# Output projection phase: staging of w_out, separate loads for merged tiles and x, and a reordered start of the pipeline

A Trainium2 kernel in raw Bass, reviewed for correctness before it was run.

## The reference

~~~python
import jax, jax.numpy as jnp
from jax import lax
import numpy as np
D_MODEL = 1024
BATCH = 1
SEQ = 2048
DEPTH = 1
RMS_EPS = 1e-6
BRANCH_WIDTH = 512
N_BRANCH = 3
A_HEADS = 8
A_HEAD_DIM = 64
A_WIDTH = A_HEADS * A_HEAD_DIM
Q_BLOCK = 128
POOL_WINDOWS = (2, 4, 8, 16)
B_GROUPS = 4
B_GROUP_DIM = 128
B_WIDTH = B_GROUPS * B_GROUP_DIM
C_GROUPS = 4
C_GROUP_DIM = 128
C_WIDTH = C_GROUPS * C_GROUP_DIM
C_CHUNK = 128
OFF_Q = 0
OFF_K = OFF_Q + A_WIDTH
OFF_V = OFF_K + A_WIDTH
OFF_F = OFF_V + A_WIDTH
OFF_P = OFF_F + A_HEADS
OFF_U = OFF_P + B_WIDTH
OFF_SV = OFF_U + C_WIDTH
OFF_G = OFF_SV + C_WIDTH
D_IN = OFF_G + N_BRANCH * D_MODEL
N_EXPERT_GROUPS = 4
EXPERTS_PER_GROUP = 8
N_EXPERTS = N_EXPERT_GROUPS * EXPERTS_PER_GROUP
TOP_K = 2
D_EXPERT = 256
MOE_BLOCK = 256
kernel_name = 'hybrid_fox_pool_sgu_hiermoe'
def rms_norm(x, g):
    xf = x.astype(jnp.float32)
    y = xf * lax.rsqrt(jnp.mean(xf * xf, axis=-1, keepdims=True) + RMS_EPS)
    return (y * g.astype(jnp.float32)).astype(x.dtype)
def forgetting_attention(q, k, v, log_f):
    S = q.shape[2]
    c = jnp.cumsum(log_f, axis=-1)
    scale = A_HEAD_DIM ** -0.5
    outs = []
    for blk in range(S // Q_BLOCK):
        q0 = blk * Q_BLOCK
        q1 = q0 + Q_BLOCK
        qb = q[:, :, q0:q1]
        kb = k[:, :, :q1]
        vb = v[:, :, :q1]
        s = jnp.einsum('bhqd,bhkd->bhqk', qb, kb).astype(jnp.float32) * scale
        s = s + c[:, :, q0:q1, None] - c[:, :, None, :q1]
        mask = (q0 + jnp.arange(Q_BLOCK))[:, None] >= jnp.arange(q1)[None, :]
        s = jnp.where(mask, s, -jnp.inf)
        p = jax.nn.softmax(s, axis=-1)
        outs.append(jnp.einsum('bhqk,bhkd->bhqd', p.astype(vb.dtype), vb))
    return jnp.concatenate(outs, axis=2)
def multiscale_pool(p, w_pool, s_pool):
    B, S, _ = p.shape
    pf = p.astype(jnp.float32)
    cs = jnp.concatenate([jnp.zeros((B, 1, B_WIDTH), jnp.float32), jnp.cumsum(pf, axis=1)], axis=1)
    t = jnp.arange(S)
    outs = []
    for g, w in enumerate(POOL_WINDOWS):
        sl = slice(g * B_GROUP_DIM, (g + 1) * B_GROUP_DIM)
        lo = jnp.maximum(t + 1 - w, 0)
        cnt = jnp.minimum(t + 1, w).astype(jnp.float32)
        win_mean = (cs[:, 1:, sl] - cs[:, lo, sl]) / cnt[None, :, None]
        pooled = (win_mean - pf[:, :, sl]).astype(p.dtype)
        outs.append(jnp.einsum('bsc,cd->bsd', pooled, w_pool[g]))
    return jnp.concatenate(outs, axis=-1) * s_pool
def spatial_gating(z, g_v, w_s, b_s):
    B, S, _ = z.shape
    u = z[..., :C_WIDTH]
    vv = z[..., C_WIDTH:].reshape(B, S // C_CHUNK, C_CHUNK, C_GROUPS, C_GROUP_DIM)
    vv = rms_norm(vv, g_v.reshape(C_GROUPS, C_GROUP_DIM))
    causal = jnp.tril(jnp.ones((C_CHUNK, C_CHUNK), w_s.dtype))
    w_c = w_s * causal
    mixed = jnp.einsum('gts,bnsgc->bntgc', w_c, vv) + b_s.T[None, None, :, :, None]
    return u * mixed.reshape(B, S, C_WIDTH)
def hybrid_mixer(h, w_in, b_fgate, b_gate, g_q, g_k, w_pool, s_pool, g_sgu, w_sgu, b_sgu, w_branch, w_out):
    B, S, _ = h.shape
    z = h @ w_in
    def heads(t):
        return t.reshape(B, S, A_HEADS, A_HEAD_DIM).transpose(0, 2, 1, 3)
    q = rms_norm(heads(z[..., OFF_Q:OFF_K]), g_q)
    k = rms_norm(heads(z[..., OFF_K:OFF_V]), g_k)
    v = heads(z[..., OFF_V:OFF_F])
    log_f = jax.nn.log_sigmoid((z[..., OFF_F:OFF_P] + b_fgate).astype(jnp.float32)).transpose(0, 2, 1)
    y_a = forgetting_attention(q, k, v, log_f).transpose(0, 2, 1, 3).reshape(B, S, A_WIDTH)
    y_b = multiscale_pool(z[..., OFF_P:OFF_U], w_pool, s_pool)
    y_c = spatial_gating(jax.nn.gelu(z[..., OFF_U:OFF_G]), g_sgu, w_sgu, b_sgu)
    gates = jax.nn.sigmoid(z[..., OFF_G:].reshape(B, S, N_BRANCH, D_MODEL) + b_gate)
    merged = (gates[:, :, 0] * (y_a @ w_branch[0])
              + gates[:, :, 1] * (y_b @ w_branch[1])
              + gates[:, :, 2] * (y_c @ w_branch[2]))
    return merged @ w_out
def hierarchical_moe(h, w_rg, b_rg, w_re, b_re, w1, w3, w2):
    B, S, D = h.shape
    N = B * S
    xt = h.reshape(N, D)
    lg = (xt @ w_rg).astype(jnp.float32) + b_rg
    pg = jax.nn.softmax(lg, axis=-1)
    grp = jnp.argmax(lg, axis=-1)
    p_grp = jnp.take_along_axis(pg, grp[:, None], axis=-1)
    le = ((xt @ w_re).astype(jnp.float32) + b_re).reshape(N, N_EXPERT_GROUPS, EXPERTS_PER_GROUP)
    le = jnp.take_along_axis(le, grp[:, None, None], axis=1)[:, 0]
    top_p, top_i = lax.top_k(jax.nn.softmax(le, axis=-1), TOP_K)
    gate = p_grp * (top_p / jnp.sum(top_p, axis=-1, keepdims=True))
    expert = grp[:, None] * EXPERTS_PER_GROUP + top_i
    A = N * TOP_K
    e_flat = expert.reshape(A).astype(jnp.int32)
    g_flat = gate.reshape(A)
    tok_flat = (jnp.arange(A, dtype=jnp.int32) // TOP_K)
    order = jnp.argsort(e_flat)
    e_sorted = e_flat[order]
    counts = jnp.bincount(e_flat, length=N_EXPERTS).astype(jnp.int32)
    start = jnp.cumsum(counts) - counts
    padded = (counts + MOE_BLOCK - 1) // MOE_BLOCK * MOE_BLOCK
    pend = jnp.cumsum(padded)
    pstart = pend - padded
    dest = pstart[e_sorted] + (jnp.arange(A, dtype=jnp.int32) - start[e_sorted])
    n_blocks = -(-(A + N_EXPERTS * (MOE_BLOCK - 1)) // MOE_BLOCK)
    P = n_blocks * MOE_BLOCK
    slot_tok = jnp.full((P,), N, jnp.int32).at[dest].set(tok_flat[order])
    slot_gate = jnp.zeros((P,), g_flat.dtype).at[dest].set(g_flat[order])
    block_start = jnp.arange(n_blocks, dtype=jnp.int32) * MOE_BLOCK
    block_expert = jnp.minimum(jnp.searchsorted(pend, block_start, side='right'), N_EXPERTS - 1)
    x_pad = jnp.concatenate([xt, jnp.zeros((1, D), xt.dtype)], axis=0)
    xs = x_pad[slot_tok].reshape(n_blocks, MOE_BLOCK, D)
    def expert_block(args):
        xb, e = args
        return (jax.nn.silu(xb @ w1[e]) * (xb @ w3[e])) @ w2[e]
    yb = lax.map(expert_block, (xs, block_expert))
    y = yb.reshape(P, D) * slot_gate[:, None].astype(yb.dtype)
    out = jax.ops.segment_sum(y, slot_tok, num_segments=N + 1)[:N]
    return out.reshape(B, S, D)
def setup_inputs(seed: int = 0) -> dict:
    key = jax.random.key(seed)
    ks = jax.random.split(key, 24)
    f32 = jnp.float32
    def nrm(k, shape, fan_in):
        return jax.random.normal(k, shape, f32) * (fan_in ** -0.5)
    def gain(k, shape):
        return 1.0 + 0.02 * jax.random.normal(k, shape, f32)
    return {
        'x': jax.random.normal(ks[0], (BATCH, SEQ, D_MODEL), f32),
        'g_mix': gain(ks[1], (DEPTH, D_MODEL)),
        'w_in': nrm(ks[2], (DEPTH, D_MODEL, D_IN), D_MODEL),
        'b_fgate': jax.random.uniform(ks[3], (DEPTH, A_HEADS), f32, 1.0, 5.0),
        'b_gate': 0.02 * jax.random.normal(ks[4], (DEPTH, N_BRANCH, D_MODEL), f32),
        'g_q': gain(ks[5], (DEPTH, A_HEAD_DIM)),
        'g_k': gain(ks[6], (DEPTH, A_HEAD_DIM)),
        'w_pool': nrm(ks[7], (DEPTH, B_GROUPS, B_GROUP_DIM, B_GROUP_DIM), B_GROUP_DIM),
        's_pool': gain(ks[8], (DEPTH, B_WIDTH)),
        'g_sgu': gain(ks[9], (DEPTH, C_WIDTH)),
        'w_sgu': nrm(ks[10], (DEPTH, C_GROUPS, C_CHUNK, C_CHUNK), C_CHUNK),
        'b_sgu': gain(ks[11], (DEPTH, C_GROUPS, C_CHUNK)),
        'w_branch': nrm(ks[12], (DEPTH, N_BRANCH, BRANCH_WIDTH, D_MODEL), BRANCH_WIDTH),
        'w_out': nrm(ks[13], (DEPTH, D_MODEL, D_MODEL), D_MODEL),
        'g_ffn': gain(ks[14], (DEPTH, D_MODEL)),
        'w_rg': nrm(ks[15], (DEPTH, D_MODEL, N_EXPERT_GROUPS), D_MODEL),
        'b_rg': 0.01 * jax.random.normal(ks[16], (DEPTH, N_EXPERT_GROUPS), f32),
        'w_re': nrm(ks[17], (DEPTH, D_MODEL, N_EXPERTS), D_MODEL),
        'b_re': 0.01 * jax.random.normal(ks[18], (DEPTH, N_EXPERTS), f32),
        'w1': nrm(ks[19], (DEPTH, N_EXPERTS, D_MODEL, D_EXPERT), D_MODEL),
        'w3': nrm(ks[20], (DEPTH, N_EXPERTS, D_MODEL, D_EXPERT), D_MODEL),
        'w2': nrm(ks[21], (DEPTH, N_EXPERTS, D_EXPERT, D_MODEL), D_EXPERT),
    }
def reference(x, g_mix, w_in, b_fgate, b_gate, g_q, g_k, w_pool, s_pool, g_sgu, w_sgu, b_sgu,
              w_branch, w_out, g_ffn, w_rg, b_rg, w_re, b_re, w1, w3, w2):
    for l in range(DEPTH):
        h = rms_norm(x, g_mix[l])
        x = x + hybrid_mixer(h, w_in[l], b_fgate[l], b_gate[l], g_q[l], g_k[l], w_pool[l], s_pool[l],
                             g_sgu[l], w_sgu[l], b_sgu[l], w_branch[l], w_out[l])
        h = rms_norm(x, g_ffn[l])
        x = x + hierarchical_moe(h, w_rg[l], b_rg[l], w_re[l], b_re[l], w1[l], w3[l], w2[l])
    return x
_drawn_inputs = setup_inputs
def setup_inputs(seed=0):
    import zlib
    import numpy as np
    out = dict(_drawn_inputs(seed))
    spreads = {}
    factors = {'b_gate': 4.178,
     'g_q': 8.0,
     'g_k': 8.0,
     's_pool': 13.511,
     'g_sgu': 24.88,
     'b_sgu': 17.294,
     'b_rg': 33.595,
     'b_re': 20.592,
     'g_ffn': 4.711}
    for name, (base, spread) in spreads.items():
        noise = np.random.default_rng([zlib.crc32(name.encode()), seed]).standard_normal(out[name].shape)
        drawn = base * np.exp(spread * noise) if base else spread * noise
        out[name] = __import__('jax').numpy.asarray(drawn.astype(out[name].dtype))
    for name, factor in factors.items():
        out[name] = (out[name] * factor).astype(out[name].dtype)
    return out
~~~

## The kernel before

This version passed the check below.

Parts that the change does not touch are left out, as marked.

~~~python
from contextlib import ExitStack
import concourse.bass as bass
from concourse import mybir
F32 = mybir.dt.float32
F32R = mybir.dt.float32r
I32 = mybir.dt.int32
U32 = mybir.dt.uint32
ALU = mybir.AluOpType
ACT = mybir.ActivationFunctionType
AX = mybir.AxisListType
P = 128
S, D = 2048, 1024
NT = S // P
KD = D // P
CH = 512
NCH = S // CH
TPC = CH // P
EPS = 1e-6
HEADS, HD = 8, 64
GROUPS = 4
WINDOWS = (2, 4, 8, 16)
HALO = 16
OFF_F, OFF_P, OFF_U, OFF_SV, OFF_G = 1536, 1544, 2056, 2568, 3080
QK_TILES, V_TILES, GATE_TILES = 8, 4, 24
T_F, T_QK = 0, 1
T_V = T_QK + QK_TILES
T_P = T_V + V_TILES
T_SU = T_P + GROUPS
T_G = T_SU + 2 * GROUPS
T_END = T_G + GATE_TILES
# ... lines 31 to 41 left out
def build_constants(nc, ident, head_ones, ones_col):
    with nc.semaphore("const_zeroed") as zeroed, nc.semaphore("const_made") as made, \
            nc.semaphore("const_cleared") as cleared, nc.Block() as block:
# ... lines 45 to 60 left out
def projection_weights(nc, ctx):
    def sb(name, dt=F32):
        return [ctx.enter_context(nc.sbuf_tensor(f"p1_{name}{i}", [P, KD, P], dt)) for i in range(2)]
    def sem(name):
        return ctx.enter_context(nc.semaphore("p1_" + name))
# ... lines 66 to 75 left out
def norm_and_transpose(nc, x, gain, ident, ones_col, w_in, weights, hT_hi, hT_lo):
    used = []
    with ExitStack() as ctx:
        def sb(name, shape, dt=F32):
            return ctx.enter_context(nc.sbuf_tensor(name, shape, dt))
        def sem(name):
            used.append(ctx.enter_context(nc.semaphore(name)))
            return used[-1]
        XB = 4
# ... lines 85 to 91 left out
        ps = ctx.enter_context(nc.psum_tensor("p0_turned", [P, 4, 4, P], F32))
# ... lines 93 to 171 left out
def project(nc, hT_hi, hT_lo, ident, head_ones, ones_col, weights, w_in, b_fgate, b_gate, g_q, g_k, w_pool, s_pool, g_sgu, w_sgu,
            b_sgu, scratch):
    used = []
    with ExitStack() as ctx:
        def sb(name, shape, dt=F32):
            return ctx.enter_context(nc.sbuf_tensor("p1_" + name, shape, dt))
        def sem(name):
            used.append(ctx.enter_context(nc.semaphore("p1_" + name)))
# ... lines 180 to 208 left out
        main = [ctx.enter_context(nc.psum_tensor(f"p1_main{i}", [P, CH], F32)) for i in range(NCH)]
        aux = [ctx.enter_context(nc.psum_tensor(f"p1_aux{i}", [P, CH], F32)) for i in range(4)]
# ... lines 211 to 435 left out
        def _(act):
# ... lines 437 to 485 left out
            def v_high(k):
# ... lines 487 to 491 left out
                else:
                    act.wait_ge(v_stored[c % 2], 16 * (k // 2))
                nc.scalar.copy(out_v[c % 2][:, :, :, 0, :], aux[c % 2][:, :].rearrange("p (n h d) -> p n h d", n=TPC, h=2)).then_inc(v_hi, 1)
            for k in range(V_TILES * NCH + 1):
                if k < V_TILES * NCH:
# ... lines 497 to 499 left out
            def p_copy(k):
# ... lines 501 to 504 left out
                else:
                    act.wait_ge(pooled_done, k - 1)
                    act.wait_ge(halo_done, k)
                nc.scalar.copy(work[c % 2][:, HALO:HALO + CH], main[c][:, :]).then_inc(bank_free[c], 1)
            def yb_scale(k):
                g, c = divmod(k, NCH)
# ... lines 511 to 521 left out
            def su_pair(g):
                t = g * 2 + T_SU
                for s in range(NCH + 1):
# ... lines 525 to 531 left out
                    if s >= 1:
                        c = s - 1
                        act.wait_ge(sv_turned, g * NCH + s)
                        if c == 0 and not isinstance(g, int):
                            act.wait_ge(mixed, g * NCH)
                        nc.scalar.copy(long_a[:, c * CH:(c + 1) * CH], aux[c % 2][:, :]).then_inc(sv_copied, 1)
                act.wait_ge(sv_summed, g * NCH + NCH)
                nc.scalar.activation(square_roots[:, :], square_sums[:, :], ACT.Sqrt, bias=eps[:, 0:1], scale=1.0 / P).then_inc(sv_rooted, 1)
# ... lines 540 to 567 left out
        def _(dve):
            dve.wait_ge(params_loaded, 16 * 11)
            dve.wait_ge(consts, 7)
            for c in range(NCH):
# ... lines 572 to 576 left out
                dve.wait_ge(bank_free[c], 1)
                dve.tensor_tensor(mag, low, mag, ALU.subtract).then_inc(f_chain, 1)
                dve.wait_ge(f_chain, 6 * c + 4)
                dve.tensor_tensor(low, low, mag, ALU.subtract).then_inc(f_chain, 1)
                dve.wait_ge(f_chain, 6 * c + 5)
                dve.tensor_tensor_scan(cum_chunk[c % 2], ones8, low,
# ... lines 583 to 588 left out
                dve.wait_ge(cum_high, c + 1)
                dve.tensor_tensor(cum_parts[c % 2][:, 1, :], cum_chunk[c % 2], cum_parts[c % 2][:, 0, :], ALU.subtract).then_inc(cum_split, 1)
            dve.wait_ge(turned_w, 1)
            dve.tensor_copy(sgu_wT[:, :, :], aux[3][:, :].rearrange("p (g t) -> p g t", g=GROUPS)).then_inc(sgu_w_ready, 1)
# ... lines 593 to 604 left out
            def low_part(u, c, i):
                k = i * (2 * NCH) + (u * NCH + c)
                dve.wait_ge(hi_done, k + 1)
                if not (isinstance(k, int) and k < 2):
                    dve.wait_ge(lo_stored[c % 2], (k - (c % 2)) * 8)
                dve.tensor_tensor(out_b[c % 2], gates[c % 2][:, :], out_a[c % 2], ALU.subtract).then_inc(lo_done, 1)
            def qk_gain_of(tile):
                return qk_gain8[:, bass.ds(tile, 1)]
# ... lines 613 to 625 left out
            for k in range(V_TILES * NCH):
                c = k % NCH
                dve.wait_ge(v_hi, k + 1)
                dve.tensor_tensor(out_v[c % 2][:, :, :, 1, :], aux[c % 2][:, :].rearrange("p (n h d) -> p n h d", n=TPC, h=2),
                                  out_v[c % 2][:, :, :, 0, :], ALU.subtract).then_inc(v_lo, 1)
            steps = 0
            E_ = HALO + CH
            for k in range(GROUPS * NCH):
# ... lines 634 to 653 left out
                if c == 0:
                    dve.tensor_tensor(work[2 + b][:, HALO:2 * HALO], src[:, HALO:2 * HALO], pool_inverse[:, g, :], ALU.mult).then_inc(sum_step, 1)
                    steps += 1
                    dve.wait_ge(sum_step, steps)
                    dve.tensor_tensor(pooled[:, 0:HALO], work[2 + b][:, HALO:2 * HALO], p[:, HALO:2 * HALO], ALU.subtract).then_inc(sum_step, 1)
                    steps += 1
                    dve.wait_ge(sum_step, steps)
                lo = HALO if c == 0 else 0
                dve.scalar_tensor_tensor(out=pooled[:, lo:CH], in0=src[:, HALO + lo:E_], scalar=1.0 / w, in1=p[:, HALO + lo:E_],
                                         op0=ALU.mult, op1=ALU.subtract).then_inc(pooled_done, 1)
            def su_pair(g):
                for c in range(NCH):
# ... lines 666 to 715 left out
def attend(nc, ident, scratch, spent=()):
    PER_HEAD = sum(groups_of(i) for i in range(NT))
    RING = 4
    AHEAD_Q = 2
    Y_TILES = HEADS * HD // P
    DEPTH = 2
    with ExitStack() as ctx:
        def sb(name, shape, dt=F32):
            return ctx.enter_context(nc.sbuf_tensor("at_" + name, shape, dt))
        def sem(name):
            return ctx.enter_context(nc.semaphore("at_" + name))
# ... lines 727 to 744 left out
        s_ps = [ctx.enter_context(nc.psum_tensor(f"at_s{b}", [P, CH], F32)) for b in range(2)]
        t_ps = [ctx.enter_context(nc.psum_tensor(f"at_t{b}", [P, 4, P], F32)) for b in range(4)]
        o_ps = [ctx.enter_context(nc.psum_tensor(f"at_o{b}", [P, CH], F32)) for b in range(2)]
# ... lines 748 to 750 left out
        KV_INC = 16 * 4
# ... lines 752 to 773 left out
        def _(sp):
            def load_q(h, c):
# ... lines 776 to 779 left out
                rows = bass.ds(h * HD, HD)
                sp.dma_start(q_high[0:HD, cols].bitcast(F32), scratch["q_rows"][0][rows, cols]).then_inc(q_loaded[c], 16)
                sp.dma_start(q_high[HD:P, cols].bitcast(F32), scratch["q_rows"][0][rows, cols]).then_inc(q_loaded[c], 16)
                sp.dma_start(q_low[0:HD, cols].bitcast(F32), scratch["q_rows"][1][rows, cols]).then_inc(q_loaded[c], 16)
            def load_k(h):
                b = h % 2
# ... lines 786 to 822 left out
        def _(pe):
            def score(h, s, j):
# ... lines 825 to 844 left out
                m.then_inc(scored, 1)
            def turn(h, s, j):
                i = tiles[s]
                n = first[s] + j
# ... lines 849 to 911 left out
        def _(act):
            def exponent(h, s):
                i = tiles[s]
                act.wait_ge(moved, h * PER_HEAD + (first[s] + groups_of(i)))
                if not (isinstance(h, int) and h == 0 and s < 2):
                    before = first[s - 2] + groups_of(tiles[s - 2]) if s >= 2 else first[s - 2 + NT] + groups_of(tiles[s - 2 + NT]) - PER_HEAD
                    act.wait_ge(turned, h * PER_HEAD + before)
                    act.wait_ge(y_done, h * NT + (s - 3)) if (s >= 4 or not isinstance(h, int) or h > 0) else None
                width = (i + 1) * P
                nc.scalar.activation(probs[s % 2][:, 0:width], scores[s % RING][:, 0:width], ACT.Exp,
                                     bias=least[:, s % RING, groups_of(i) - 1:groups_of(i)], scale=-1.0,
                                     accum_out=row_sum[:, s % 4:s % 4 + 1]).then_inc(exped, 1)
            def high_part(h, s, j):
# ... lines 925 to 928 left out
                count = min(4, tiles[s] + 1 - 4 * j)
                nc.scalar.copy(turned_hi[n % 4][:, 0:count, :], t_ps[n % 4][:, 0:count, :]).then_inc(high, 1)
            def head(h, last):
                for s in range(NT):
# ... lines 933 to 944 left out
            for n in range(1, Y_TILES * NCH, 2):
                f, c = divmod(n, NCH)
                act.wait_ge(y_turned, n + 1)
                nc.scalar.copy(scores[f][:, c * CH:(c + 1) * CH], t_ps[n % 4][:, :, :].rearrange("p a b -> p (a b)")).then_inc(yT_copied[1], 1)
        @block.vector
        def _(dve):
            dve.wait_ge(consts, 3)
            dve.tensor_copy(mask[:, :], mask_f[:, :]).then_inc(ones_set, 1)
            dve.tensor_copy(ident_r[:, :], ident[:, :]).then_inc(ones_set, 1)
            dve.tensor_copy(q_low[HD:HD + 2, :], ones_f[HD:HD + 2, :]).then_inc(ones_set, 1)
            dve.memset(least[:, :, :], 0.0).then_inc(ones_set, 1)
# ... lines 956 to 967 left out
            def low_part(h, s, j):
# ... lines 969 to 971 left out
                dve.tensor_tensor(turned_lo[n % 4][:, 0:count, :], t_ps[n % 4][:, 0:count, :], turned_hi[n % 4][:, 0:count, :],
                                  ALU.subtract).then_inc(low, 1)
            def finish_a(h, s):
                dve.reciprocal(row_inv[:, s % 2:s % 2 + 1], row_sum[:, s % 4:s % 4 + 1]).then_inc(inverted, 1)
            def finish_b(h, s):
                dve.wait_ge(weighed, h * PER_HEAD + (first[s] + groups_of(tiles[s])))
                dve.wait_ge(inverted, h * NT + (s + 1))
                dve.tensor_scalar(y_part[:, s % 2, :], o_ps[s % 2][:, 0:HD], row_inv[:, s % 2:s % 2 + 1], None, ALU.mult).then_inc(half, 1)
            def finish_c(h, s):
                dve.wait_ge(half, h * NT + (s + 1))
# ... lines 982 to 1018 left out
BR_K = 4
N_BR = 3
def merge(nc, ones_col, w_branch, scratch):
    YT = N_BR * BR_K
    NF = KD
    with ExitStack() as ctx:
        def sb(name, shape, dt=F32):
            return ctx.enter_context(nc.sbuf_tensor("me_" + name, shape, dt))
        def sem(name):
            return ctx.enter_context(nc.semaphore("me_" + name))
# ... lines 1029 to 1036 left out
        ps = [ctx.enter_context(nc.psum_tensor(f"me_ps{i}", [P, CH], F32)) for i in range(2 * N_BR)]
# ... lines 1038 to 1048 left out
        def _(sp):
            def load_y(c, b):
                if c == 3:
                    sp.wait_ge(product, (NF - 1) * 2 * N_BR + N_BR)
                k = slice(b * BR_K, (b + 1) * BR_K)
                sp.dma_start(y_lo[c % 3][:, k, :].bitcast(F32), y_view[:, k, c * CH:(c + 1) * CH]).then_inc(y_loaded[c][b], 16)
            def load_w(half, f, b):
                t = f + half * NF
                if not (isinstance(t, int) and t < 2):
                    sp.wait_ge(w_split, t - 1)
                sp.dma_start(raw[b][:, :, :], w_view[:, :, bass.ds(f * P, P)]).then_inc(w_loaded[b], 16)
            def load_gates(half, f, c):
                n = (f + half * NF) * 2 + c
# ... lines 1062 to 1109 left out
        def _(pool):
            def split(b, t):
                if isinstance(t, int):
                    pool.wait_ge(w_loaded[b], 16 * (t // 2 + 1))
                else:
                    pool.wait_ge(w_loaded[b], t * 8 + (16 - 8 * b))
                if not (isinstance(t, int) and t < 2):
                    pool.wait_ge(product, (t - 1) * (2 * N_BR))
                pool.tensor_tensor(w_hi[b][:, :, :], raw[b][:, :, :], ones_col[:, 0:1, None].broadcast_to(list(raw[b].shape)), ALU.mult).then_inc(w_split_hi, 1)
                pool.wait_ge(w_split_hi, t + 1)
                pool.tensor_tensor(w_lo[b][:, :, :], raw[b][:, :, :], w_hi[b][:, :, :], ALU.subtract).then_inc(w_split, 1)
            split(0, 0)
            split(1, 1)
# ... lines 1123 to 1126 left out
        def _(pe):
            def features(half, i):
                for u in range(2):
                    t = i * 2 + (half * NF + u)
                    for c in range(2):
                        slot = (2 * half + c) % 3
                        for b in range(N_BR):
# ... lines 1134 to 1143 left out
                            for k in range(b * BR_K, (b + 1) * BR_K):
                                for w, y in ((w_hi, y_hi), (w_hi, y_lo), (w_lo, y_hi)):
                                    m = nc.tensor.matmul(ps[c * N_BR + b][:, :], w[u][:, k, :], y[slot][:, k, :], start=(q == 0), stop=(q == 3 * BR_K - 1))
                                    q += 1
                            m.then_inc(product, 1)
            features(0, 0)
            with pe.Fori(1, NF // 2) as i:
# ... lines 1151 to 1158 left out
        def _(act):
            for c in range(NCH):
                for b in range(N_BR):
                    act.wait_ge(y_loaded[c][b], 16)
                    nc.scalar.copy(part_of(y_hi, c, b), part_of(y_lo, c, b).bitcast(F32)).then_inc(y_high, 1)
        @block.vector
        def _(dve):
            def low(c, b):
                dve.wait_ge(y_high, branch(c, b) + 1)
                dve.tensor_tensor(part_of(y_lo, c, b), part_of(y_lo, c, b).bitcast(F32), part_of(y_hi, c, b), ALU.subtract).then_inc(y_low, 1)
            def gate_and_add(t, c):
                for b in range(N_BR):
                    n = t * (2 * N_BR) + (c * N_BR + b)
                    dve.wait_ge(product, n + 1)
                    if b == 0:
                        dve.wait_ge(g_loaded[c], t * 16 + 16)
# ... lines 1175 to 1204 left out
N_GROUP, PER_GROUP = 4, 8
N_EXP = N_GROUP * PER_GROUP
N_LOGIT = N_GROUP + N_EXP
FE = 256
FK = FE // P
LOADED = 3
TOP = 2
BLOCKS = (S * TOP) // P + N_EXP
AHEAD = 4
TABLE = BLOCKS + AHEAD
PAD = 16384
def project_out(nc, ones_col, staging, x, w_out, g_ffn, w_rg, b_rg, w_re, b_re, ident, logits, scratch):
    with ExitStack() as ctx:
        def sb(name, shape, dt=F32):
            return ctx.enter_context(nc.sbuf_tensor("po_" + name, shape, dt))
        def sem(name):
            return ctx.enter_context(nc.semaphore("po_" + name))
        w_raw = [staging[:, b, 0, :] for b in range(2)]
        w_hi, w_lo = sb("w_hi", [P, KD, D], F32R), sb("w_lo", [P, KD, D], F32R)
        m_raw = [sb(f"m_raw{b}", [P, KD, P]) for b in range(2)]
        m_hi = [sb(f"m_hi{b}", [P, KD, P], F32R) for b in range(2)]
        m_lo = [sb(f"m_lo{b}", [P, KD, P], F32R) for b in range(2)]
        xt = [sb(f"x{b}", [P, D]) for b in range(2)]
        x2 = [sb(f"x2{b}", [P, D]) for b in range(2)]
# ... lines 1229 to 1234 left out
        sums, rms, rstd = sb("sums", [P, 2]), sb("rms", [P, 2]), sb("rstd", [P, 2])
        eps = sb("eps", [P, 1])
        o_ps = [[ctx.enter_context(nc.psum_tensor(f"po_o{b}{j}", [P, CH], F32)) for j in range(2)] for b in range(2)]
        t_ps = [ctx.enter_context(nc.psum_tensor(f"po_t{j}", [P, 4, P], F32)) for j in range(2)]
        r_ps = [ctx.enter_context(nc.psum_tensor(f"po_r{b}", [P, CH], F32)) for b in range(2)]
        params, eps_set = sem("params"), sem("eps_set")
        w_loaded = [sem(f"w_loaded{b}") for b in range(2)]
        m_loaded = [sem(f"m_loaded{b}") for b in range(2)]
        x2_stored = [sem(f"x2_stored{b}") for b in range(2)]
        h2_stored = [sem(f"h2_stored{b}") for b in range(2)]
        w_high, w_low, m_high, m_low = sem("w_high"), sem("w_low"), sem("m_high"), sem("m_low")
        product, x2_half, squared, rooted, inverted, h2_done = (sem("product"), sem("x2_half"), sem("squared"), sem("rooted"),
                                                                sem("inverted"), sem("h2_done"))
        turned, copied, routed, logged = sem("turned"), sem("copied"), sem("routed"), sem("logged")
        block = ctx.enter_context(nc.Block())
        m_view = scratch["merged"].rearrange("f p s -> p f s")
        def rows(ap, i):
            return ap[bass.ds(i * P, P), :]
        @block.sync
        def _(sp):
            def load_tile(i, b):
                if not isinstance(i, int) or i >= 2:
                    sp.wait_ge(x2_half, i * 2 - 2)
                    sp.wait_ge(m_low, i - 1)
                sp.dma_start(m_raw[b][:, :, :], m_view[:, :, bass.ds(i * P, P)]).then_inc(m_loaded[b], 16)
                sp.dma_start(xt[b][:, :], rows(x, i)).then_inc(m_loaded[b], 16)
            def store_tile(i, b):
                sp.wait_ge(x2_half, i * 2 + 2)
                sp.dma_start(rows(scratch["x2"], i), x2[b][:, :]).then_inc(x2_stored[b], 16)
                sp.wait_ge(h2_done, i + 1)
                sp.dma_start(rows(scratch["h2"], i), h2[b][:, :]).then_inc(h2_stored[b], 16)
            load_tile(0, 0)
            for k in range(KD):
                if k >= 2:
                    sp.wait_ge(w_low, k - 1)
                sp.dma_start(w_raw[k % 2][:, :], w_out[0, k * P:(k + 1) * P, :]).then_inc(w_loaded[k % 2], 16)
            with nc.allow_non_contiguous_dma("small parameters"):
                sp.dma_start(gain[:, :], g_ffn.rearrange("o d -> (o d)").partition_broadcast(P)).then_inc(params, 16)
                sp.dma_start(b_route[:, 0:N_GROUP], b_rg.rearrange("o d -> (o d)").partition_broadcast(P)).then_inc(params, 16)
                sp.dma_start(b_route[:, N_GROUP:N_LOGIT], b_re.rearrange("o d -> (o d)").partition_broadcast(P)).then_inc(params, 16)
                sp.dma_start(w_route[:, :, 0:N_GROUP], w_rg.rearrange("o (k p) n -> p (o k) n", p=P)).then_inc(params, 16)
                sp.dma_start(w_route[:, :, N_GROUP:N_LOGIT], w_re.rearrange("o (k p) n -> p (o k) n", p=P)).then_inc(params, 16)
            load_tile(1, 1)
            with sp.Fori(0, NT // 2 - 1) as i:
                for b in range(2):
                    store_tile(i * 2 + b, b)
                    load_tile(i * 2 + (b + 2), b)
            for b in range(2):
                store_tile(NT - 2 + b, b)
            for b in range(2):
                sp.wait_ge(x2_stored[b], 16 * NT // 2)
                sp.wait_ge(h2_stored[b], 16 * NT // 2)
        @block.gpsimd
        def _(pool):
            pool.memset(eps[:, :], EPS).then_inc(eps_set, 1)
            def split(i, b):
                if isinstance(i, int):
                    pool.wait_ge(m_loaded[b], 32 * (i // 2 + 1))
                else:
                    pool.wait_ge(m_loaded[b], i * 16 + (32 - 16 * b))
                if not isinstance(i, int) or i >= 2:
                    pool.wait_ge(product, i * 2 - 2)
                pool.tensor_tensor(m_hi[b][:, :, :], m_raw[b][:, :, :], ones_col[:, 0:1, None].broadcast_to([P, KD, P]), ALU.mult).then_inc(m_high, 1)
                pool.wait_ge(m_high, i + 1)
                pool.tensor_tensor(m_lo[b][:, :, :], m_raw[b][:, :, :], m_hi[b][:, :, :], ALU.subtract).then_inc(m_low, 1)
            split(0, 0)
            split(1, 1)
            with pool.Fori(1, NT // 2) as i:
                split(i * 2, 0)
                split(i * 2 + 1, 1)
        @block.tensor
        def _(pe):
            def out_product(i, b, j):
                if j == 0:
                    pe.wait_ge(m_low, i + 1)
                    if not isinstance(i, int) or i >= 2:
                        pe.wait_ge(x2_half, i * 2 - 2)
                cols = slice(j * CH, (j + 1) * CH)
                n = 0
                for k in range(KD):
                    if isinstance(i, int) and i == 0 and j == 0:
                        pe.wait_ge(w_low, k + 1)
                    for m, w in ((m_hi, w_hi), (m_hi, w_lo), (m_lo, w_hi)):
                        q = nc.tensor.matmul(o_ps[b][j][:, :], m[b][:, k, :], w[:, k, cols], start=(n == 0), stop=(n == 3 * KD - 1))
                        n += 1
                q.then_inc(product, 1)
            def turn(i, b):
                pe.wait_ge(h2_done, i + 1)
                for j in range(2):
# ... lines 1324 to 1328 left out
                    m.then_inc(turned, 1)
            def route_product(i, b):
                pe.wait_ge(copied, i * 2 + 2)
                if not isinstance(i, int) or i >= 2:
                    pe.wait_ge(logged, i - 1)
                for k in range(KD):
                    m = nc.tensor.matmul(r_ps[b][:, 0:N_LOGIT], h2T[b][:, k, :], w_route[:, k, :], start=(k == 0), stop=(k == KD - 1))
                m.then_inc(routed, 1)
            out_product(0, 0, 0)
            out_product(0, 0, 1)
            out_product(1, 1, 0)
            turn(0, 0)
            out_product(1, 1, 1)
            pe.wait_ge(params, 80)
            route_product(0, 0)
            with pe.Fori(1, NT // 2) as i:
                for b in range(2):
                    out_product(i * 2 + b, b, 0)
                    turn(i * 2 + (b - 1), 1 - b)
                    out_product(i * 2 + b, b, 1)
                    route_product(i * 2 + (b - 1), 1 - b)
            turn(NT - 1, 1)
            route_product(NT - 1, 1)
        @block.scalar
        def _(act):
            for k in range(KD):
                act.wait_ge(w_loaded[k % 2], 16 * (k // 2 + 1))
                nc.scalar.copy(w_hi[:, k, :], w_raw[k % 2][:, :]).then_inc(w_high, 1)
            act.wait_ge(eps_set, 1)
            def root(i, b):
                act.wait_ge(x2_half, i * 2 + 2)
                if not (isinstance(i, int) and i == 0):
                    act.wait_ge(rooted, i)
                nc.scalar.activation(squares[:, :], x2[b][:, :], ACT.Square, accum_out=sums[:, b:b + 1]).then_inc(squared, 1)
# ... lines 1363 to 1366 left out
            def copy_turned(i, b):
                for j in range(2):
                    act.wait_ge(turned, i * 2 + (j + 1))
                    if not isinstance(i, int) or i >= 2:
                        act.wait_ge(routed, i - 1)
                    nc.scalar.copy(h2T[b][:, 4 * j:4 * j + 4, :], t_ps[j][:, :, :]).then_inc(copied, 1)
            root(0, 0)
            copy_turned(0, 0)
            root(1, 1)
            with act.Fori(1, NT // 2) as i:
                for b in range(2):
                    copy_turned(i * 2 + (b - 1), 1 - b)
                    root(i * 2 + b, b)
            copy_turned(NT - 1, 1)
        @block.vector
        def _(dve):
            for k in range(KD):
                dve.wait_ge(w_high, k + 1)
                dve.tensor_tensor(w_lo[:, k, :], w_raw[k % 2][:, :], w_hi[:, k, :], ALU.subtract).then_inc(w_low, 1)
            dve.wait_ge(params, 80)
            def residual(i, b):
                for j in range(2):
                    dve.wait_ge(product, i * 2 + (j + 1))
                    if j == 0:
                        if isinstance(i, int):
                            dve.wait_ge(m_loaded[b], 32 * (i // 2 + 1))
                        else:
                            dve.wait_ge(m_loaded[b], i * 16 + (32 - 16 * b))
                        if isinstance(i, int) and i < 2:
                            pass
                        elif isinstance(i, int):
                            dve.wait_ge(x2_stored[b], 16 * (i // 2))
                        else:
                            dve.wait_ge(x2_stored[b], i * 8 - 8 * b)
                    cols = slice(j * CH, (j + 1) * CH)
                    dve.tensor_tensor(x2[b][:, cols], o_ps[b][j][:, :], xt[b][:, cols], ALU.add).then_inc(x2_half, 1)
                dve.wait_ge(rooted, i + 1)
                dve.reciprocal(rstd[:, b:b + 1], rms[:, b:b + 1]).then_inc(inverted, 1)
# ... lines 1405 to 1410 left out
            def log(i, b):
                dve.wait_ge(routed, i + 1)
                dve.tensor_tensor(logits[:, bass.ds(i, 1), :].rearrange("p a n -> p (a n)"), r_ps[b][:, 0:N_LOGIT], b_route[:, :], ALU.add).then_inc(logged, 1)
            residual(0, 0)
            residual(1, 1)
# ... lines 1416 to 1422 left out
def expert_weights(nc, ctx):
    def sb(name, shape):
        return ctx.enter_context(nc.sbuf_tensor("ex_" + name, shape, F32))
    return {"in": sb("raw_in", [P, LOADED, KD, 2 * FE]), "out": sb("raw_out", [P, LOADED, FK, D]),
            "loaded": [ctx.enter_context(nc.semaphore(f"ex_w_loaded{b}")) for b in range(2)]}
# ... lines 1428 to 1444 left out
def route(nc, logits, gates, slots, plan, w1, w3, w2, weights):
    with ExitStack() as ctx:
        def sb(name, shape, dt=F32):
            return ctx.enter_context(nc.sbuf_tensor("ro_" + name, shape, dt))
        def sem(name):
            return ctx.enter_context(nc.semaphore("ro_" + name))
# ... lines 1451 to 1477 left out
        MULTIPLES = -(-(N_EXP + 2) // LOADED)
# ... lines 1479 to 1482 left out
        ps_before = ctx.enter_context(nc.psum_tensor("ro_ps_before", [P, NT, N_EXP], F32))
        ps_total = ctx.enter_context(nc.psum_tensor("ro_ps_total", [P, NT, N_EXP], F32))
        ps_slot = ctx.enter_context(nc.psum_tensor("ro_ps_slot", [P, CH], F32))
# ... lines 1486 to 1529 left out
        def _(dve):
# ... lines 1531 to 1538 left out
            step(dve.tensor_reduce(g_max[:, :, :], lg, AX.X, ALU.max))
            dve.tensor_tensor(g_rel[:, :, :], lg, g_max[:, :, :].broadcast_to([P, NT, N_GROUP]), ALU.subtract).then_inc(asked, 1)
            dve.wait_ge(asked, 1)
            step(dve.tensor_scalar(g_cand[:, :, :], g_rel[:, :, :], 0.0, -64.0, ALU.is_ge, ALU.mult))
# ... lines 1543 to 1566 left out
            dve.tensor_tensor(both_r[:, :].rearrange("p (t e) -> p t e", t=NT), onehot[0][:, :, :], onehot[1][:, :, :], ALU.add).then_inc(hot, 1)
            dve.tensor_tensor(ratio[:, :, :], best[1][:, :, :], best[0][:, :, :], ALU.subtract).then_inc(asked, 1)
            dve.wait_ge(exped, 2)
            step(dve.tensor_reduce(g_sum[:, :, :], g_exp[:, :, :], AX.X, ALU.add))
# ... lines 1571 to 1637 left out
def experts(nc, w1, w3, w2, weights, ident, slots, plan, scratch):
    with ExitStack() as ctx:
        def sb(name, shape, dt=F32):
            return ctx.enter_context(nc.sbuf_tensor("ex_" + name, shape, dt))
        def sem(name):
            return ctx.enter_context(nc.semaphore("ex_" + name))
# ... lines 1644 to 1657 left out
        x_ps = [ctx.enter_context(nc.psum_tensor(f"ex_ps_x{j}", [P, 4, P], F32)) for j in range(2)]
        h_ps = [ctx.enter_context(nc.psum_tensor(f"ex_ps_h{b}", [P, 2 * FE], F32)) for b in range(2)]
        i_ps = ctx.enter_context(nc.psum_tensor("ex_ps_i", [P, 4, P], F32))
        y_ps = [ctx.enter_context(nc.psum_tensor(f"ex_ps_y{j}", [P, CH], F32)) for j in range(2)]
# ... lines 1662 to 1670 left out
        LOADS = 3 * 16
# ... lines 1672 to 1694 left out
        def _(pool):
# ... lines 1696 to 1703 left out
            def out_low_part(b, u):
                wait_pair(pool, w_loaded, b, u, LOADS)
                r = buffer_of(pool, b)
                pool.wait_ge(out_high, b + 1)
                pool.tensor_tensor(out_lo[u][:, :, :], raw_out[:, bass.ds(r, 1), :, :].rearrange("p a k n -> p (a k) n"),
                                   out_hi[u][:, :, :], ALU.subtract).then_inc(out_low, 1)
            def store_rows(b, u):
                if not isinstance(b, int) or b >= 2:
# ... lines 1712 to 1812 left out
        def _(act):
            def in_high_part(b, u):
                wait_pair(act, w_loaded, b, u, LOADS)
                r = buffer_of(act, b)
                if not isinstance(b, int) or b >= 2:
                    act.wait_ge(inner_done, b - 1)
                for k in range(KD):
                    nc.scalar.copy(in_hi[u][:, k, :], raw_in[:, bass.ds(r, 1), k, :].rearrange("p a n -> p (a n)")).then_inc(in_high, 1)
                return r
            def out_high_part(b, u, r):
                if not isinstance(b, int) or b >= 2:
                    act.wait_ge(y_product, b * 2 - 2)
                nc.scalar.copy(out_hi[u][:, :, :], raw_out[:, bass.ds(r, 1), :, :].rearrange("p a k n -> p (a k) n")).then_inc(out_high, 1)
            def x_high_part(b, u):
                for j in range(2):
                    act.wait_ge(x_turned, b * 2 + (j + 1))
                    if not isinstance(b, int) or b >= 2:
                        act.wait_ge(inner_done, b - 1)
                    nc.scalar.copy(xT_hi[u][:, 4 * j:4 * j + 4, :], x_ps[j][:, :, :]).then_inc(x_high, 1)
            def silu(b, u):
                act.wait_ge(inner_done, b + 1)
# ... lines 1834 to 1836 left out
            def i_high_part(b, u):
                act.wait_ge(i_turned, b + 1)
                if not isinstance(b, int) or b >= 2:
                    act.wait_ge(y_product, b * 2 - 2)
                nc.scalar.copy(iT_hi[u][:, :, :], i_ps[:, 0:FK, :]).then_inc(i_high, 1)
            def step(b, u, last):
                if not last:
# ... lines 1844 to 1864 left out
        def _(dve):
            def in_low_part(b, u):
                r = buffer_of(dve, b)
                for k in range(KD):
                    dve.wait_ge(in_high, b * KD + (k + 1))
                    dve.tensor_tensor(in_lo[u][:, k, :], raw_in[:, bass.ds(r, 1), k, :].rearrange("p a n -> p (a n)"), in_hi[u][:, k, :],
                                      ALU.subtract).then_inc(in_low, 1)
            def x_low_part(b, u):
                for j in range(2):
                    dve.wait_ge(x_high, b * 2 + (j + 1))
                    dve.tensor_tensor(xT_lo[u][:, 4 * j:4 * j + 4, :], x_ps[j][:, :, :], xT_hi[u][:, 4 * j:4 * j + 4, :], ALU.subtract).then_inc(x_low, 1)
            def set_inner(b, u):
                dve.wait_ge(silu_done, b + 1)
                dve.tensor_tensor(inner[:, :], inner[:, :], h_ps[u][:, FE:2 * FE], ALU.mult).then_inc(inner_set, 1)
            def i_low_part(b, u):
                dve.wait_ge(i_high, b + 1)
                dve.tensor_tensor(iT_lo[u][:, :, :], i_ps[:, 0:FK, :], iT_hi[u][:, :, :], ALU.subtract).then_inc(i_low, 1)
            def copy_y(b, u):
                for j in range(2):
# ... lines 1884 to 1909 left out
def combine(nc, gates, out, scratch):
    RING = 4
    with ExitStack() as ctx:
        def sb(name, shape, dt=F32):
            return ctx.enter_context(nc.sbuf_tensor("co_" + name, shape, dt))
        def sem(name):
            return ctx.enter_context(nc.semaphore("co_" + name))
# ... lines 1917 to 1924 left out
        def _(sp):
            for t in range(NT):
                b, rows = t % RING, slice(t * P, (t + 1) * P)
                if t >= RING:
                    sp.wait_ge(stored[b], 16 * (t // RING))
                sp.dma_start(x2[b][:, :], scratch["x2"][rows, :]).then_inc(loaded[b], 16)
                sp.dma_start(y[b][:, :, :], y_view[rows, :, :]).then_inc(loaded[b], 16)
        @block.vector
        def _(dve):
# ... lines 1934 to 1949 left out
def hybrid_layer(nc, x, g_mix, w_in, b_fgate, b_gate, g_q, g_k, w_pool, s_pool, g_sgu, w_sgu, b_sgu, w_branch, w_out,
                 g_ffn, w_rg, b_rg, w_re, b_re, w1, w3, w2, out):
    x, out = x.rearrange("o s d -> (o s) d"), out.rearrange("o s d -> (o s) d")
    def dram(name, shape):
        return nc.dram_tensor(name, shape, F32, kind="Internal").ap()
# ... lines 1955 to 1970 left out
    with nc.sbuf_tensor("ident", [P, P], F32) as ident, nc.sbuf_tensor("ones_col", [P, 1], F32) as ones_col:
        with nc.sbuf_tensor("head_ones", [P, P], F32) as head_ones, nc.sbuf_tensor("hT_hi", [P, KD, S], F32R) as hT_hi, \
                nc.sbuf_tensor("hT_lo", [P, KD, S], F32R) as hT_lo, ExitStack() as ctx:
# ... lines 1974 to 1978 left out
        attend(nc, ident, scratch, spent)
        merge(nc, ones_col, w_branch, scratch)
        with nc.sbuf_tensor("gates", [P, NT, TOP], F32) as gates, nc.sbuf_tensor("slots", [P, 2, TABLE], I32) as slots, \
                nc.sbuf_tensor("plan", [P, 4, TABLE], I32) as plan, ExitStack() as ctx:
            weights = expert_weights(nc, ctx)
            with nc.sbuf_tensor("logits", [P, NT, N_LOGIT], F32) as logits:
                project_out(nc, ones_col, weights["out"], x, w_out, g_ffn, w_rg, b_rg, w_re, b_re, ident, logits, scratch)
                route(nc, logits, gates, slots, plan, w1, w3, w2, weights)
            experts(nc, w1, w3, w2, weights, ident, slots, plan, scratch)
            combine(nc, gates, out, scratch)
_INS = ["x", "g_mix", "w_in", "b_fgate", "b_gate", "g_q", "g_k", "w_pool", "s_pool", "g_sgu", "w_sgu", "b_sgu",
        "w_branch", "w_out", "g_ffn", "w_rg", "b_rg", "w_re", "b_re", "w1", "w3", "w2"]
_OUTS = [((1, S, D), "float32")]
def kernel(**inputs):
# ... lines 1993 to 1998 left out
    for name in _INS:
        a = _np.ascontiguousarray(inputs[name])
        arrays[f"in_{name}_dram"] = a
        args.append(nc.dram_tensor(f"in_{name}_dram", a.shape, _mybir.dt.from_np(a.dtype), kind="ExternalInput").ap())
    for i, (shape, dtype) in enumerate(_OUTS):
        dt = _mybir.dt.from_np(_np.dtype(dtype))
        args.append(nc.dram_tensor(f"out_{i}_dram", shape, dt, kind="ExternalOutput").ap())
# ... lines 2006 to 2010 left out
~~~

## The change

The change lets the output projection start sooner. All eight row blocks of `w_out` get their own place in the still idle expert input-weight buffer and their own semaphore, so their loads no longer wait for one another. Loads of merged tiles are separated from loads of `x` and run two tiles further ahead. The first two tiles are multiplied together while the weight blocks arrive, which fills four PSUM accumulators, and the later products, transposes and routing products are rearranged around that longer prologue.

~~~diff
--- before.py
+++ after.py
@@ -1218,9 +1218,10 @@
         def sb(name, shape, dt=F32):
             return ctx.enter_context(nc.sbuf_tensor("po_" + name, shape, dt))
         def sem(name):
             return ctx.enter_context(nc.semaphore("po_" + name))
-        w_raw = [staging[:, b, 0, :] for b in range(2)]
+        w_raw = [staging[:, k * D // (KD * CH), (k * D // CH) % KD:(k * D // CH) % KD + D // CH, :].rearrange("p a n -> p (a n)")
+                 for k in range(KD)]
         w_hi, w_lo = sb("w_hi", [P, KD, D], F32R), sb("w_lo", [P, KD, D], F32R)
         m_raw = [sb(f"m_raw{b}", [P, KD, P]) for b in range(2)]
         m_hi = [sb(f"m_hi{b}", [P, KD, P], F32R) for b in range(2)]
         m_lo = [sb(f"m_lo{b}", [P, KD, P], F32R) for b in range(2)]
@@ -1237,10 +1238,11 @@
         o_ps = [[ctx.enter_context(nc.psum_tensor(f"po_o{b}{j}", [P, CH], F32)) for j in range(2)] for b in range(2)]
         t_ps = [ctx.enter_context(nc.psum_tensor(f"po_t{j}", [P, 4, P], F32)) for j in range(2)]
         r_ps = [ctx.enter_context(nc.psum_tensor(f"po_r{b}", [P, CH], F32)) for b in range(2)]
         params, eps_set = sem("params"), sem("eps_set")
-        w_loaded = [sem(f"w_loaded{b}") for b in range(2)]
+        w_loaded = [sem(f"w_loaded{k}") for k in range(KD)]
         m_loaded = [sem(f"m_loaded{b}") for b in range(2)]
+        x_loaded = [sem(f"x_loaded{b}") for b in range(2)]
         x2_stored = [sem(f"x2_stored{b}") for b in range(2)]
         h2_stored = [sem(f"h2_stored{b}") for b in range(2)]
         w_high, w_low, m_high, m_low = sem("w_high"), sem("w_low"), sem("m_high"), sem("m_low")
         product, x2_half, squared, rooted, inverted, h2_done = (sem("product"), sem("x2_half"), sem("squared"), sem("rooted"),
@@ -1251,35 +1253,44 @@
         def rows(ap, i):
             return ap[bass.ds(i * P, P), :]
         @block.sync
         def _(sp):
-            def load_tile(i, b):
+            def load_merged(i, b):
+                if not isinstance(i, int) or i >= 2:
+                    sp.wait_ge(m_low, i - 1)
+                sp.dma_start(m_raw[b][:, :, :], m_view[:, :, bass.ds(i * P, P)]).then_inc(m_loaded[b], 16)
+            def load_x(i, b):
                 if not isinstance(i, int) or i >= 2:
                     sp.wait_ge(x2_half, i * 2 - 2)
-                    sp.wait_ge(m_low, i - 1)
-                sp.dma_start(m_raw[b][:, :, :], m_view[:, :, bass.ds(i * P, P)]).then_inc(m_loaded[b], 16)
-                sp.dma_start(xt[b][:, :], rows(x, i)).then_inc(m_loaded[b], 16)
+                sp.dma_start(xt[b][:, :], rows(x, i)).then_inc(x_loaded[b], 16)
             def store_tile(i, b):
                 sp.wait_ge(x2_half, i * 2 + 2)
                 sp.dma_start(rows(scratch["x2"], i), x2[b][:, :]).then_inc(x2_stored[b], 16)
                 sp.wait_ge(h2_done, i + 1)
                 sp.dma_start(rows(scratch["h2"], i), h2[b][:, :]).then_inc(h2_stored[b], 16)
-            load_tile(0, 0)
+            load_merged(0, 0)
             for k in range(KD):
-                if k >= 2:
-                    sp.wait_ge(w_low, k - 1)
-                sp.dma_start(w_raw[k % 2][:, :], w_out[0, k * P:(k + 1) * P, :]).then_inc(w_loaded[k % 2], 16)
+                sp.dma_start(w_raw[k], w_out[0, k * P:(k + 1) * P, :]).then_inc(w_loaded[k], 16)
+                if k == 0:
+                    load_merged(1, 1)
+            load_merged(2, 0)
+            load_x(0, 0)
+            load_merged(3, 1)
+            load_x(1, 1)
             with nc.allow_non_contiguous_dma("small parameters"):
                 sp.dma_start(gain[:, :], g_ffn.rearrange("o d -> (o d)").partition_broadcast(P)).then_inc(params, 16)
                 sp.dma_start(b_route[:, 0:N_GROUP], b_rg.rearrange("o d -> (o d)").partition_broadcast(P)).then_inc(params, 16)
                 sp.dma_start(b_route[:, N_GROUP:N_LOGIT], b_re.rearrange("o d -> (o d)").partition_broadcast(P)).then_inc(params, 16)
                 sp.dma_start(w_route[:, :, 0:N_GROUP], w_rg.rearrange("o (k p) n -> p (o k) n", p=P)).then_inc(params, 16)
                 sp.dma_start(w_route[:, :, N_GROUP:N_LOGIT], w_re.rearrange("o (k p) n -> p (o k) n", p=P)).then_inc(params, 16)
-            load_tile(1, 1)
-            with sp.Fori(0, NT // 2 - 1) as i:
+            with sp.Fori(0, NT // 2 - 2) as i:
                 for b in range(2):
+                    load_merged(i * 2 + (b + 4), b)
                     store_tile(i * 2 + b, b)
-                    load_tile(i * 2 + (b + 2), b)
+                    load_x(i * 2 + (b + 2), b)
+            for b in range(2):
+                store_tile(NT - 4 + b, b)
+                load_x(NT - 2 + b, b)
             for b in range(2):
                 store_tile(NT - 2 + b, b)
             for b in range(2):
                 sp.wait_ge(x2_stored[b], 16 * NT // 2)
@@ -1288,11 +1299,11 @@
         def _(pool):
             pool.memset(eps[:, :], EPS).then_inc(eps_set, 1)
             def split(i, b):
                 if isinstance(i, int):
-                    pool.wait_ge(m_loaded[b], 32 * (i // 2 + 1))
+                    pool.wait_ge(m_loaded[b], 16 * (i // 2 + 1))
                 else:
-                    pool.wait_ge(m_loaded[b], i * 16 + (32 - 16 * b))
+                    pool.wait_ge(m_loaded[b], i * 8 + (16 - 8 * b))
                 if not isinstance(i, int) or i >= 2:
                     pool.wait_ge(product, i * 2 - 2)
                 pool.tensor_tensor(m_hi[b][:, :, :], m_raw[b][:, :, :], ones_col[:, 0:1, None].broadcast_to([P, KD, P]), ALU.mult).then_inc(m_high, 1)
                 pool.wait_ge(m_high, i + 1)
@@ -1303,18 +1314,27 @@
                 split(i * 2, 0)
                 split(i * 2 + 1, 1)
         @block.tensor
         def _(pe):
+            def first_products():
+                for k in range(KD):
+                    pe.wait_ge(w_low, k + 1)
+                    for i in range(2):
+                        if k == 0:
+                            pe.wait_ge(m_low, i + 1)
+                        for j in range(2):
+                            for n, (m, w) in enumerate(((m_hi, w_hi), (m_hi, w_lo), (m_lo, w_hi))):
+                                q = nc.tensor.matmul(o_ps[i][j][:, :], m[i][:, k, :], w[:, k, j * CH:(j + 1) * CH],
+                                                     start=(k == 0 and n == 0), stop=(k == KD - 1 and n == 2))
+                            if k == KD - 1:
+                                q.then_inc(product, 1)
             def out_product(i, b, j):
                 if j == 0:
                     pe.wait_ge(m_low, i + 1)
-                    if not isinstance(i, int) or i >= 2:
-                        pe.wait_ge(x2_half, i * 2 - 2)
+                    pe.wait_ge(x2_half, i * 2 - 2)
                 cols = slice(j * CH, (j + 1) * CH)
                 n = 0
                 for k in range(KD):
-                    if isinstance(i, int) and i == 0 and j == 0:
-                        pe.wait_ge(w_low, k + 1)
                     for m, w in ((m_hi, w_hi), (m_hi, w_lo), (m_lo, w_hi)):
                         q = nc.tensor.matmul(o_ps[b][j][:, :], m[b][:, k, :], w[:, k, cols], start=(n == 0), stop=(n == 3 * KD - 1))
                         n += 1
                 q.then_inc(product, 1)
@@ -1333,16 +1353,21 @@
                     pe.wait_ge(logged, i - 1)
                 for k in range(KD):
                     m = nc.tensor.matmul(r_ps[b][:, 0:N_LOGIT], h2T[b][:, k, :], w_route[:, k, :], start=(k == 0), stop=(k == KD - 1))
                 m.then_inc(routed, 1)
-            out_product(0, 0, 0)
-            out_product(0, 0, 1)
-            out_product(1, 1, 0)
+            first_products()
+            out_product(2, 0, 0)
             turn(0, 0)
-            out_product(1, 1, 1)
+            out_product(2, 0, 1)
             pe.wait_ge(params, 80)
             route_product(0, 0)
-            with pe.Fori(1, NT // 2) as i:
+            turn(1, 1)
+            out_product(3, 1, 0)
+            route_product(1, 1)
+            turn(2, 0)
+            out_product(3, 1, 1)
+            route_product(2, 0)
+            with pe.Fori(2, NT // 2) as i:
                 for b in range(2):
                     out_product(i * 2 + b, b, 0)
                     turn(i * 2 + (b - 1), 1 - b)
                     out_product(i * 2 + b, b, 1)
@@ -1351,10 +1376,10 @@
             route_product(NT - 1, 1)
         @block.scalar
         def _(act):
             for k in range(KD):
-                act.wait_ge(w_loaded[k % 2], 16 * (k // 2 + 1))
-                nc.scalar.copy(w_hi[:, k, :], w_raw[k % 2][:, :]).then_inc(w_high, 1)
+                act.wait_ge(w_loaded[k], 16)
+                nc.scalar.copy(w_hi[:, k, :], w_raw[k]).then_inc(w_high, 1)
             act.wait_ge(eps_set, 1)
             def root(i, b):
                 act.wait_ge(x2_half, i * 2 + 2)
                 if not (isinstance(i, int) and i == 0):
@@ -1370,10 +1395,10 @@
                     if not isinstance(i, int) or i >= 2:
                         act.wait_ge(routed, i - 1)
                     nc.scalar.copy(h2T[b][:, 4 * j:4 * j + 4, :], t_ps[j][:, :, :]).then_inc(copied, 1)
             root(0, 0)
+            root(1, 1)
             copy_turned(0, 0)
-            root(1, 1)
             with act.Fori(1, NT // 2) as i:
                 for b in range(2):
                     copy_turned(i * 2 + (b - 1), 1 - b)
                     root(i * 2 + b, b)
@@ -1381,18 +1406,18 @@
         @block.vector
         def _(dve):
             for k in range(KD):
                 dve.wait_ge(w_high, k + 1)
-                dve.tensor_tensor(w_lo[:, k, :], w_raw[k % 2][:, :], w_hi[:, k, :], ALU.subtract).then_inc(w_low, 1)
+                dve.tensor_tensor(w_lo[:, k, :], w_raw[k], w_hi[:, k, :], ALU.subtract).then_inc(w_low, 1)
             dve.wait_ge(params, 80)
             def residual(i, b):
                 for j in range(2):
                     dve.wait_ge(product, i * 2 + (j + 1))
                     if j == 0:
                         if isinstance(i, int):
-                            dve.wait_ge(m_loaded[b], 32 * (i // 2 + 1))
+                            dve.wait_ge(x_loaded[b], 16 * (i // 2 + 1))
                         else:
-                            dve.wait_ge(m_loaded[b], i * 16 + (32 - 16 * b))
+                            dve.wait_ge(x_loaded[b], i * 8 + (16 - 8 * b))
                         if isinstance(i, int) and i < 2:
                             pass
                         elif isinstance(i, int):
                             dve.wait_ge(x2_stored[b], 16 * (i // 2))
@@ -1981,9 +2006,9 @@
         with nc.sbuf_tensor("gates", [P, NT, TOP], F32) as gates, nc.sbuf_tensor("slots", [P, 2, TABLE], I32) as slots, \
                 nc.sbuf_tensor("plan", [P, 4, TABLE], I32) as plan, ExitStack() as ctx:
             weights = expert_weights(nc, ctx)
             with nc.sbuf_tensor("logits", [P, NT, N_LOGIT], F32) as logits:
-                project_out(nc, ones_col, weights["out"], x, w_out, g_ffn, w_rg, b_rg, w_re, b_re, ident, logits, scratch)
+                project_out(nc, ones_col, weights["in"], x, w_out, g_ffn, w_rg, b_rg, w_re, b_re, ident, logits, scratch)
                 route(nc, logits, gates, slots, plan, w1, w3, w2, weights)
             experts(nc, w1, w3, w2, weights, ident, slots, plan, scratch)
             combine(nc, gates, out, scratch)
 _INS = ["x", "g_mix", "w_in", "b_fgate", "b_gate", "g_q", "g_k", "w_pool", "s_pool", "g_sgu", "w_sgu", "b_sgu",
~~~

## The check

The check is the build for the chip, then a run in the instruction-level simulator with its race detector on. The run must end, and the outputs must be finite and agree with the reference within bounds. The ways it can end:

A. it passes
B. a data race: two accesses to the same memory (SBUF, PSUM or DRAM) that nothing orders, a PSUM bank conflict among them
C. a semaphore race: a wait that different increments can meet, or an increment or clear that is not ordered with a wait and can change what the wait sees
D. deadlock or hang: instructions wait on each other for ever, whether the build finds the cycle, the simulator stops, or the run times out
E. NaN or inf turns up in an output or on the way
F. wrong values: finite, but they differ from the reference by more than the check allows
G. a read of memory that was never written or still holds another tile's data, or an access out of bounds
H. the build refuses the kernel: no space, an operand or instruction that the hardware rules do not allow, or a check of the builder such as low-precision accumulation
I. the chip stops the program with an error

## The review, before the run

**Staging layout.** `staging` is now `[P, 3, 8, 512]`. For k = 0..7, `k * D // (KD * CH)` gives 0,0,0,0,1,1,1,1 and `(k * D // CH) % KD` gives 0,2,4,6,0,2,4,6. Each slice takes two rows of 512, which are contiguous and merge to `[P, 1024]`. The eight regions are disjoint, so dropping the `w_low` wait before a load is sound. `project_out` finishes with `raw_in` before `route` loads experts, in a later block. This is the same phase boundary that protected `raw_out` before.

**Weights.** ACT waits `w_loaded[k]` at 16, DVE waits `w_high`, and PE waits `w_low >= k + 1`. Each load semaphore has a single DMA.

**Merged tiles.** Pool's wait `i * 8 + (16 - 8 * b)` is 32 for tiles 2 and 3 and 48 for tile 4, matching one DMA per tile. `load_merged(i)` waits `m_low >= i - 1`, so split(i-2) has finished with `m_raw[b]` and has already passed its `m_loaded` wait. Two loads on one semaphore are never in flight together. Tiles 0..3 come from the prologue and 4..15 from six trips.

**x tiles.** Prologue loads are 0 and 1, the loop gives 2..13, and the tail gives 14 and 15. `load_x(i)` waits `x2_half >= 2i - 2`, which is the second addition of residual(i-2). DVE's `x_loaded` count is 32 for tiles 2 and 3. Stores are 0..11, then 12..13, then 14..15, so the final wait of 128 per buffer is met.

**first_products.** Four full banks `o_ps[i][j]` accumulate interleaved. Each has one start at k=0, n=0 and one stop at k=7, n=2, and no bank is shared. `product` rises 1,2,3,4 in the order (0,0),(0,1),(1,0),(1,1), as residual expects. Split(2) waits `product >= 2`, by which time every read of `m_hi[0]` and `m_lo[0]` is done. Split(3) waits 4. The accumulation order within each bank is unchanged.

**PE order.** Turns and routing products 0, 1, 2 are in the prologue, 3..14 in `pe.Fori(2, NT // 2)`, and 15 at the end.
- `o_ps`: out_product(2) waits `x2_half >= 2` and out_product(3) waits 4.
- `t_ps`: turn(1) follows route_product(0), which waits `copied >= 2`. Turn(2) follows route_product(1), which waits 4.
- `h2`: residual(2) normalises after `product >= 6`, which is out_product(2,0,1) and comes after turn(0). Residual(3) needs 8, after turn(1).
- `r_ps`: route_product(2) waits `logged >= 1`.

**Deadlock.** `load_merged(t+4)` needs split(t+2), which needs both products of tile t. Between those products PE runs turn(t-1), or an earlier turn in the prologue, so it needs at most `h2_done >= t`. SP has already passed store_tile(t-1), which waits for that same value, and has issued the x loads needed. In the prologue, tile 3's second product needs turn(2), hence residual(2). Its `load_x(2,0)` and store_tile(0) are issued on trip 0, and the dependent `load_merged(7,1)` only on trip 1.

ACT runs root(1) before copy_turned(0). Root(1) needs `x2_half >= 4`, which needs `product >= 4` and `x_loaded`. Route_product(1) precedes turn(2), so DVE can log tiles 0 and 1 either before or after residual(2).

**Least trust.** `project_out` now takes eight more semaphores (six for `w_loaded`, two for `x_loaded`). `spent` passed to `attend` suggests that semaphores of earlier phases are cleared for reuse. Those phases appear to use many, so eight more should fit. The omitted bodies of `turn` and the end of `residual` are the other unseen part, but the orderings above hold without extra waits there.

SBUF use does not grow and the bank count stays at 8.

A 88%, B 3%, C 2%, D 3%, E 0.5%, F 1%, G 0.5%, H 1.5%, I 0.5%

Forecast: A

## The result

The version passed the check.

## Which parts matter

Each of these was run through the same check:

- the change without its part at lines 1255 to 1281 (from `def load_tile(i, b):`) of the kernel before: failed with a semaphore race ("SemaphoreRace: Pool (I-10568) waits for semaphore $236 po_m_loaded0 >= 16, which can be met by SP (I-10454) (incremented it to 16) and also by SP (I-10455) (incremented it to 32): on hardware the wait may pass after either.")
- the change without its part at lines 1385 to 1985 (from `dve.tensor_tensor(w_lo[:, k, :], w_raw[k % 2][:, :], w_hi[:, k, :], AL`) of the kernel before: was refused by the build ("IndexError: slice (Some(2), Some(4), None) for dimension 2 is out of range [0, 2] for [128, 3, 2, 1024] /   line 2031, in kernel: hybrid_layer(nc, *args) /   line 2010, in hybrid_layer: project_out(nc, ones_col, weights["out"], x, w_out, g_ffn, w_rg, b_rg, w_re, b_re, ident, logits, scratch)")

## Why

**Result.** The version passed. Two runs with a part left out settle two of the places below. The rest is counted from the printed lines, and every slip marked "not run" is reasoning.

**Merged-tile loads.** Pool now waits `i * 8 + (16 - 8 * b)`, or 16 for the first tile of each buffer. That count is right only because one DMA per tile increments `m_loaded[b]`; `x` goes to `x_loaded[b]`. The run with the old SP loader kept both DMAs on `m_loaded[b]`. It failed with a semaphore race: Pool's wait for `po_m_loaded0 >= 16` could be met by either of two SP instructions.

Running further ahead stays safe because `load_merged` waits `m_low >= i - 1`. For tile 2 that is 1, so split(0) has passed its `m_loaded[0]` wait and read `m_raw[0]`. A wait of `i - 2` would have let tile 2 land on tile 0's data with both loads on one semaphore (not run).

**Weight staging.** With KD = 8 and CH = 512, the `w_raw` slices start at rows 0, 2, 4, 6 of buffer 0 and then of buffer 1. They are eight disjoint two-row pieces, so no load needs a `w_low` wait, and each has its own semaphore for ACT's wait of 16. The slices fit only `weights["in"]`. With the last part left out, `project_out` received `weights["out"]` and the build refused slice 2:4 of `[128, 3, 2, 1024]`. That refusal came first, so the run says nothing about the DVE wait changes in the same part.

**First products.** Four accumulation groups are open at once, each in its own `[P, CH]` F32 tensor, which is one 2 KiB bank. The Trainium skill's page "PSUM — Partial Sum Buffer" states that a starting matmul clears written-bits in its own bank only, so interleaving is harmless there. `start=(k == 0 and n == 0)` opens each group once. A plain `n == 0` would discard the sum at every k (not run). At k = 7 `product` rises to 1 and 2 for tile 0, then 3 and 4 for tile 1. This matches split(2)'s wait of 2 and split(3)'s wait of 4.

**x tiles and trip counts.** `load_x(i)` waits `x2_half >= 2i - 2` from tile 2 on, the second addition of residual(i-2). DVE's `x_loaded` count is 32 for tiles 2 and 3. Six SP trips cover merged tiles 4 to 15 and x tiles 2 to 13; the tail loads x tiles 14 and 15. Keeping the old seven trips would have asked for merged tiles 16 and 17 (not run).

**Progress.** In SP order, `load_x(2, 0)` stands in trip 0 and `load_merged(7, 1)` in trip 1. The latter waits `m_low >= 6`, so it needs split(5), which waits `product >= 8`, the end of `out_product(3, 1, 1)`. In PE order `turn(2, 0)` comes just before that product and needs residual(2). Residual(2)'s x tile was issued a trip earlier, so this chain closes without a cycle as far as the printed lines show.

The parameter loads now sit behind `load_merged(3, 1)`, which waits `m_low >= 2`. Splits 0 and 1 have no `product` wait, so that wait cannot depend on DVE, which itself waits for `params`.

**Not settled.** The DVE loop, parts of `turn` and `root` and the end of `residual` are left out. Their order against the new PE prologue rests on the pass alone. No run isolates the PE or ACT reordering.

## On a chip

Whether the earlier start saves time on a chip, and whether F32R rounding there matches the simulator, rests on nothing shown. The Trainium skill's page "DMA: Bandwidth & Descriptors" says that DMAs of one queue need not complete in issue order. By the code, the weight, merged and x loads do not rely on that order, since each such load in flight has its own semaphore.

## The review in hindsight

The forecast was right. A step that a run bears out was "matching one DMA per tile", together with "Two loads on one semaphore are never in flight together". The run with the old SP loader failed on exactly that semaphore. The layout arithmetic for `w_raw` was equally sound: the other run was refused once the staging buffer no longer had eight rows of 512.

One step was left open. The deadlock section never follows the parameter loads, which now sit behind `load_merged(3, 1)` and its wait of `m_low >= 2`, while DVE waits `params` before its first residual. It is safe because `split` waits on `product` only for tiles from 2 upward, a line that was there to quote.

The place named as least trusted, the semaphore budget, turned out to fit. The other unseen part it named, the omitted lines of `turn` and the end of `residual`, has no run of its own.

## What to carry to other kernels

When loads that shared a semaphore are separated, recount every wait on it together with the increments. A wait that either of two DMAs in flight can meet while the other has not landed is a semaphore race even if the totals come out right. When a staging area moves to another tensor, work the slice indices out against that tensor's shape for every block.
